# A change to a kernel

A Trainium2 kernel in Tile. Each change is traced through the code before it is run; then its result is given, and at the end why.

## The inputs

From the reference program:

~~~python
D_MODEL = 2048
BATCH = 1
SEQ = 512
DEPTH = 1
HEAD_DIM = 128
N_HEADS_TOTAL = D_MODEL // HEAD_DIM
N_HEADS_A = N_HEADS_TOTAL // 2
N_HEADS_B = N_HEADS_TOTAL - N_HEADS_A
DIFF_QK_DIM = HEAD_DIM // 2
WIDTH_A = N_HEADS_A * HEAD_DIM
WIDTH_B = N_HEADS_B * HEAD_DIM
MIX_WIDTH = WIDTH_A + WIDTH_B
IN_PROJ_WIDTH = 3 * WIDTH_A + 3 * WIDTH_B
DILATED_PATTERNS = ((128, 1), (512, 4), (2048, 16))
D_FF = -(-8 * D_MODEL // (3 * 256)) * 256
ROPE_THETA = 10000.0
RMS_EPS = 1e-6
Q_BLOCK = 128
kernel_name = "hymba_dilated_diffattn_swiglu_block"
_drawn_inputs = setup_inputs
def setup_inputs(seed: int = 0) -> dict:
    key = jax.random.key(seed)
    ks = jax.random.split(key, 20)
    f32 = jnp.float32
    def nrm(k, shape, scale):
        return jax.random.normal(k, shape, f32) * scale
    def gain(k):
        return 1.0 + nrm(k, (DEPTH, D_MODEL), 0.05)
    x = jax.random.normal(ks[0], (BATCH, SEQ, D_MODEL), f32)
    c = jax.random.normal(ks[1], (BATCH, D_MODEL), f32)
    offset = jax.random.randint(ks[2], (BATCH, 1), 0, 4096, dtype=jnp.int32)
    positions = offset + jnp.arange(SEQ, dtype=jnp.int32)[None, :]
    return {
        "x": x,
        "c": c,
        "positions": positions,
        "w_ada": nrm(ks[3], (DEPTH, D_MODEL, 6 * D_MODEL), 0.5 * D_MODEL ** -0.5),
        "b_ada": nrm(ks[4], (DEPTH, 6 * D_MODEL), 0.02),
        "g_pre_attn": gain(ks[5]),
        "w_in": nrm(ks[6], (DEPTH, D_MODEL, IN_PROJ_WIDTH), D_MODEL ** -0.5),
        "g_out_a": 1.0 + nrm(ks[7], (DEPTH, HEAD_DIM), 0.05),
        "lambda_q1": nrm(ks[8], (DEPTH, DIFF_QK_DIM), 0.1),
        "lambda_k1": nrm(ks[9], (DEPTH, DIFF_QK_DIM), 0.1),
        "lambda_q2": nrm(ks[10], (DEPTH, DIFF_QK_DIM), 0.1),
        "lambda_k2": nrm(ks[11], (DEPTH, DIFF_QK_DIM), 0.1),
        "g_subln_b": 1.0 + nrm(ks[12], (DEPTH, HEAD_DIM), 0.05),
        "w_out": nrm(ks[13], (DEPTH, MIX_WIDTH, D_MODEL), MIX_WIDTH ** -0.5),
        "g_post_attn": gain(ks[14]),
        "g_pre_ffn": gain(ks[15]),
        "w_gate": nrm(ks[16], (DEPTH, D_MODEL, D_FF), D_MODEL ** -0.5),
        "w_up": nrm(ks[17], (DEPTH, D_MODEL, D_FF), D_MODEL ** -0.5),
        "w_down": nrm(ks[18], (DEPTH, D_FF, D_MODEL), D_FF ** -0.5),
        "g_post_ffn": gain(ks[19]),
    }
def setup_inputs(seed=0):
    import zlib
    import numpy as np
    out = dict(_drawn_inputs(seed))
    spreads = {}
    factors = {'g_pre_attn': 4.086,
     'g_out_a': 4.675,
     'lambda_q1': 5.218,
     'lambda_k1': 53.05,
     'lambda_q2': 64.0,
     'g_subln_b': 6.436,
     'g_post_attn': 3.52,
     'g_pre_ffn': 2.808,
     'g_post_ffn': 4.0,
     'lambda_k2': 8.0}
    for name, (base, spread) in spreads.items():
        noise = np.random.default_rng([zlib.crc32(name.encode()), seed]).standard_normal(out[name].shape)
        drawn = base * np.exp(spread * noise) if base else spread * noise
        out[name] = __import__('jax').numpy.asarray(drawn.astype(out[name].dtype))
    for name, factor in factors.items():
        out[name] = (out[name] * factor).astype(out[name].dtype)
    return out
~~~

## The kernel

This version passes the check below. Parts that the changes do not touch are left out, as marked.

~~~python
import math
import concourse.bass as bass
from concourse import mybir
F = mybir.dt.float32
R = mybir.dt.float32r
I32 = mybir.dt.int32
AF = mybir.ActivationFunctionType
OP = mybir.AluOpType
S, D, DFF = 512, 2048, 5632
KC = D // 128
EPS = 1e-6
SCALE_A = 128 ** -0.5
# ... lines 13 to 28 left out
def body(tc, t):
# ... lines 30 to 33 left out
    with ctx:
        cp = ctx.enter_context(tc.tile_pool(name="consts", bufs=1))
        up = ctx.enter_context(tc.tile_pool(name="units", bufs=1))
        wp = ctx.enter_context(tc.tile_pool(name="weights", bufs=3))
        sp = ctx.enter_context(tc.tile_pool(name="small", bufs=8))
        dp = ctx.enter_context(tc.tile_pool(name="spill", bufs=1, space=bass.MemoryType.DRAM))
        pp = ctx.enter_context(tc.tile_pool(name="psum", bufs=1, space=bass.MemoryType.PSUM))
        ctx.enter_context(tc.manual_schedule())
        def U(tag, shape, dt=F, name=None):
            return up.tile(shape, dt, tag=tag, name=name or tag)
        def PS(b, shape=(128, 512)):
            return pp.tile(list(shape), F, tag=f"b{b}", name=f"b{b}")
        cst = cp.tile([128, 310], F, name="cst")
        ident, col, colg, c_in = cst[:, 0:128], cst[:, 128:288], cst[:, 288:294], cst[:, 294:310]
# ... lines 48 to 52 left out
        tabs = U("T0", [128, 4, 512], name="tabs")
# ... lines 54 to 231 left out
        def mm_x(ps, whi, wlo, ahi, alo, start, stop, **kw):
            pe.matmul(ps, ahi, whi, start=start, stop=False, **kw)
            pe.matmul(ps, ahi, wlo, start=False, stop=False, **kw)
            pe.matmul(ps, alo, whi, start=False, stop=stop, **kw)
# ... lines 236 to 251 left out
        steps = []
        def add(kind, src, mm, **kw):
            steps.append(dict(kind=kind, src=src, mm=mm, **kw))
            return len(steps) - 1
        from collections import defaultdict
        start_ev = defaultdict(list)
        pe_ev = defaultdict(list)
        mid_ev = defaultdict(list)
        post_ev = defaultdict(list)
        aux = defaultdict(list)
# ... lines 262 to 266 left out
        bank = {}
        V = {}
        QK = {}
        def proj_group_w(kcs, banks, key, korder=range(KC)):
# ... lines 271 to 274 left out
                def mm(hi, lo, half, j=j):
                    if j == 0 and half == 0:
                        for b in range(n):
                            bank[key, b] = PS(banks[b])
                    hi4 = hi.rearrange("p (k c) -> p k c", k=kcs)
                    lo4 = lo.rearrange("p (k c) -> p k c", k=kcs)
                    work = [(b, k) for b in range(n) for k in range(kcs)]
                    h = len(work) // 2
                    for b, k in (work[:h] if half == 0 else work[h:]):
                        kc = korder[j * kcs + k]
                        c = slice(128 * b, 128 * b + 128)
                        mm_w(bank[key, b], hi4[:, k, c], lo4[:, k, c], *hh(kc),
                             j == 0 and k == 0, j == ntile - 1 and k == kcs - 1)
# ... lines 288 to 292 left out
                def mm(hi, lo, half, j=j):
                    hi4 = hi.rearrange("p (k c) -> p k c", k=2)
                    lo4 = lo.rearrange("p (k c) -> p k c", k=2)
                    for tb in (0, 1) if half == 0 else (2, 3):
                        if j == 0:
                            bank[key, tb] = PS(banks[tb])
                        for k in range(2):
                            kc = 2 * j + k
                            mm_x(bank[key, tb], hi4[:, k, :], lo4[:, k, :],
                                 *hh(kc, slice(128 * tb, 128 * tb + 128)), kc == 0, kc == KC - 1)
# ... lines 303 to 307 left out
                def mm(hi, lo, half, j=j):
                    kc = KORDER2[j]
                    if j == 0 and half == 0:
                        for b in range(8):
                            bank[key, b] = PS(b)
                    if half == 0:
                        for tb in range(4):
                            mm_x(bank[key, tb], hi[:, 0:512], lo[:, 0:512], *hh(kc, slice(128 * tb, 128 * tb + 128)),
                                 j == 0, j == KC - 1)
                    else:
                        for b in range(4):
                            c = slice(512 + 128 * b, 640 + 128 * b)
                            mm_w(bank[key, 4 + b], hi[:, c], lo[:, c], *hh(kc), j == 0, j == KC - 1)
# ... lines 321 to 370 left out
        units = []
# ... lines 372 to 504 left out
        def place_unit(n, kind, head, qbs, hn, s):
            s0, s0b, s1, s1b, s2 = unit_stages(n, kind, head, qbs)
# ... lines 507 to 551 left out
        post_late = defaultdict(list)
# ... lines 553 to 555 left out
        post_end = defaultdict(list)
# ... lines 557 to 642 left out
        for part in range(2):
# ... lines 644 to 685 left out
        def a_head(h):
            bk = [0, 1] if h % 2 == 0 else [2, 3]
# ... lines 688 to 701 left out
        LR = ["R4", "R5", "R8", "R9", "R6", "R7", "R10", "R11"]
        KP_ORDER = [4, 5, 6, 7, 0, 1, 2, 3]
        def mix_split(hf, kc):
# ... lines 705 to 709 left out
            hi, lo = mixhl[hf, kc // 8][:, kc % 8, :], mixhl[hf, 2 + kc // 8][:, kc % 8, :]
# ... lines 711 to 713 left out
        for hf in range(2):
            for r in range(2):
                for jj, kp in enumerate(KP_ORDER):
                    for cl in range(2):
                        cg = 2 * r + cl
                        def mm(hi, lo, half, hf=hf, r=r, jj=jj, kp=kp, cl=cl):
                            hi4 = hi.rearrange("p (k c) -> p k c", k=2)
                            lo4 = lo.rearrange("p (k c) -> p k c", k=2)
                            tb = half
                            if jj == 0:
                                bank["wo", hf, r, cl, tb] = PS(4 * r + 2 * cl + tb)
                            for k in range(2):
                                kc = 2 * kp + k
                                ts_ = slice(128 * tb, 128 * tb + 128)
                                mm_x(bank["wo", hf, r, cl, tb], hi4[:, k, :], lo4[:, k, :],
                                     mixhl[hf, kc // 8][:, kc % 8, ts_], mixhl[hf, 2 + kc // 8][:, kc % 8, ts_],
                                     jj == 0 and k == 0, jj == 7 and k == 1)
# ... lines 731 to 733 left out
        for jj, kp in enumerate(KP_ORDER):
            for k in range(2):
                kc = 2 * kp + k
                s = wsteps[0, 0, jj, 0]
                post_ev[(W0 - 3, W0 - 2, W0 - 1, W0)[jj] if jj < 4 else s - 4].append(lambda kc=kc: mix_split(0, kc))
                post_ev[wsteps[0, 1, jj, 0]].append(lambda kc=kc: mix_split(1, kc))
        SA = {}
        def sa(name, j, tb, lo):
            if name[0] == "E":
# ... lines 743 to 749 stand in the diff
            for gu in range(2):
                for kh in range(2):
                    for j in range(4):
                        def mm(hi, lo, half, hf=hf, gu=gu, kh=kh, j=j):
                            hi4 = hi.rearrange("p (k c) -> p k c", k=2)
                            lo4 = lo.rearrange("p (k c) -> p k c", k=2)
                            tb = half
                            if kh == 0 and j == 0:
                                bank["f0", hf, gu, tb] = PS(2 * gu + tb)
                            for k in range(2):
                                a = f"A{hf + 1}{kh + 1}"
                                mm_x(bank["f0", hf, gu, tb], hi4[:, k, :], lo4[:, k, :],
                                     sa(a, 2 * j + k, tb, 0), sa(a, 2 * j + k, tb, 1),
                                     kh == 0 and j == 0 and k == 0, kh == 1 and j == 3 and k == 1)
                        add("w", wgu[0, 2 * gu + kh, j], mm)
        F1 = len(steps)
        SLOTS = [("m1", "A11", "X"), ("P", "E1", "Y"), ("Q", "E2", "X"), ("Y2", "E4", "Y"), ("R", "E3", "X"),
                 ("m2", "A12", "W"), ("T", "A22", "X")]
        rawt, USE = {}, {}
        def s_bank(g, kind):
            return {"X": (0, 1) if g % 2 else (2, 3), "Y": (4, 5), "W": (6, 7)}[kind]
        for g in range(1, 11):
            for name, a, bk in SLOTS:
                for j in range(4):
                    def mm(hi, lo, half, g=g, name=name, a=a, bk=bk, j=j):
                        hi4 = hi.rearrange("p (k c) -> p k c", k=2)
                        lo4 = lo.rearrange("p (k c) -> p k c", k=2)
                        tb = half
                        first = name in ("m1", "P", "m2") and j == 0
                        if first:
                            bank["s", g, bk, tb] = PS(s_bank(g, bk)[tb])
                        for k in range(2):
                            mm_x(bank["s", g, bk, tb], hi4[:, k, :], lo4[:, k, :],
                                 sa(a, 2 * j + k, tb, 0), sa(a, 2 * j + k, tb, 1),
# ... lines 784 to 822 stand in the diff
        def ada_use(n, ch, half):
            def go(raw):
                ada_dot(raw, half, red[:, 2 + n, half, ch:ch + 1])
            return go
        silud = dp.tile([128, 2048], F, name="silud")
# ... lines 828 to 835 left out
        rowd = dp.tile([2, 16, 128], F, name="rowd")
        def ada_row(n, b):
            which = n - 2
            r = red[:, 2 + n, 0, :]
            def go_dve():
                dve.tensor_tensor(r, r, red[:, 2 + n, 1, :], op=OP.add)
                dve.tensor_tensor(r, r, cslice(6 + 2 * which), op=OP.add)
                dve.tensor_tensor(r, r, cslice(7 + 2 * which), op=OP.mult)
# ... lines 844 to 854 stand in the diff
            return go_dve, go_pe, load
        for i in range(W0, W0 + NW):
            dve_cost[i] += 0.6
        for i, c in dve_late.items():
            dve_cost[i] += c
        todo = [(hn, k, h, qbs) for hn, (k, h) in enumerate(order)
                for qbs in (((0,), (1,), (2,), (3,)) if k == "B" else ((0, 1), (2,), (3,)))]
        ada_todo = [(n, ch, hf) for n in (2, 0, 1) for ch in range(16) for hf in range(2)]
# ... lines 863 to 880 left out
        for i in range(W0 + 60):
# ... lines 882 to 905 left out
            while ada_todo and i < W0 + 46 and i >= 1 and t_dve + 1.14 <= t_end + (M_ADA if i < W0 else M_ADAW) and \
                    t_dma + 1.45 <= t_end + M_DMA and len(aux[i]) < NAUX:
                t_dma += 1.45
                n, ch, hf = ada_todo.pop(0)
# ... lines 910 to 915 left out
                elif n == 2 and ch == 15 and hf:
                    row = ada_row(2, 6)
                    post_end[i].append(row[0])
                    mid_ev[i + 2].insert(0, row[1])
                    rows_todo.append(row[2])
            if rows_todo and scored is not None and i > scored:
                start_ev[i].append(rows_todo.pop())
            t_pe = t_end
        for h in range(4, 8):
            place_late(h, h + 8, W0 + 1 + (h - 4))
        assert not todo and not rq and not rows_todo, (len(todo), len(rq))
        assert not ada_todo
# ... lines 928 to 943 stand in the diff
        XU = {0: "P1", 1: "P4", 2: "P1", 3: "P4"}
        def wo_alloc(hf):
            for tb in (2 * hf, 2 * hf + 1):
                HF["u", tb] = U(UU[tb], [128, 2048], name=f"u{tb}")
                HF["ss", tb] = sp.tile([128, 8], F, name="wss", tag="wss", bufs=4)
        def wo_xload(hf):
            for tb in (2 * hf, 2 * hf + 1):
                HF["x", tb] = U(XU[tb], [128, 2048], name=f"x{tb}")
                sync.dma_start(HF["x", tb], xtok[tb])
        def wo_evac(hf, r, cl, tl_):
            tb = 2 * hf + tl_
            cg = 2 * r + cl
            ps = bank["wo", hf, r, cl, tl_]
# ... lines 957 to 959 left out
        def rstd(ss, n):
            if n > 1:
                dve.reduce_sum(ss[:, 5:6], ss[:, 0:n], axis=mybir.AxisListType.X)
                src = ss[:, 5:6]
            else:
                src = ss[:, 0:1]
            dve.tensor_scalar(ss[:, 6:7], src, 1.0 / D, EPS, op0=OP.mult, op1=OP.add)
            pool.tensor_tensor(ss[:, 7:8], ss[:, 6:7], mhalf[:, 0:1], op=OP.pow)
# ... lines 968 to 983 left out
        def h2_tr(hf, i, b):
            st = {}
            def go_pe():
# ... lines 987 to 992 left out
            def go_v():
                ps = st["p"]
# ... lines 995 to 1002 left out
                for k in range(2):
                    a = f"A{hf + 1}{k + 1}"
                    hi, lo = SA[a, 0][:, i, :], SA[a, 1][:, i, :]
# ... lines 1006 to 1009 left out
        class Pieces:
            def __init__(self):
                self.free = []
            def add(self, *pieces):
                self.free += pieces
            def get(self, only=None):
                for n, p in enumerate(self.free):
                    if only is None or p[0] in only:
                        return self.free.pop(n)
                return None
        stage, rawp = Pieces(), Pieces()
        def cut(tag, name, n=2):
            v = U(tag, [128, n, 1024], name=name)
            return [(tag, v[:, k, :]) for k in range(n)]
        def v3(p, a):
            return p[1].rearrange("p (a c) -> p a c", a=a)
        esum = {}
        def e_load(j):
            if j < 8:
                p = stage.get()
                sync.dma_start(v3(p, 4), h2d[j])
                esum[j] = p
        def e_sums(j):
            h, e = v3(esum[j], 4), stage.get()
            o = v3(e, 4)
            dve.tensor_tensor(o[:, 0, :], h[:, 2, :], h[:, 3, :], op=OP.subtract)
            dve.tensor_tensor(o[:, 1, :], o[:, 0, :], h[:, 0, :], op=OP.subtract)
            dve.tensor_tensor(o[:, 2, :], h[:, 0, :], h[:, 2, :], op=OP.subtract)
# ... lines 1038 to 1071 stand in the diff
            for tb in range(2):
                g, dst = bank["f0", hf, 0, tb], v3(p, 2)[:, tb, :]
                act.activation(dst, g, AF.Sigmoid)
                dve.tensor_tensor(dst, dst, g, op=OP.mult)
        def f0_up(hf):
            for tb in range(2):
                dst = v3(ffn["f0", hf], 2)[:, tb, :]
                dve.tensor_tensor(dst, dst, bank["f0", hf, 1, tb], op=OP.mult)
        def s_copy(g, what, bk):
            p = ffn[g, what] = stage.get()
# ... lines 1082 to 1097 left out
        def s_act2a(g):
            tmp = ffn[g, "c21"] = stage.get()
            for tb in range(2):
                act.activation(v3(tmp, 2)[:, tb, :], bank["s", g, "X", tb], AF.Sigmoid)
                dve.tensor_tensor(v3(tmp, 2)[:, tb, :], v3(tmp, 2)[:, tb, :], bank["s", g, "X", tb], op=OP.mult)
        def s_act2b(g):
            tmp, y = ffn[g, "c21"][1], ffn.pop((g, "y1"))
            dve.tensor_tensor(tmp, tmp, y[1], op=OP.mult)
            stage.add(y)
        def stage_alloc(n):
            if n == 0:
                stage.add(*cut("P6", "stage6"))
                sb = U("SB", [128, 1024], name="stageb")
# ... lines 1111 to 1131 stand in the diff
            at(4).append(lambda g=g: s_copy(g, "s1", "X"))
            at(8).append(lambda g=g: s_copy(g, "y1", "Y"))
            at(12).append(lambda g=g: s_copy(g, "u2", "X"))
            at(16).append(lambda g=g: s_comb(g, "u2", "Y", OP.subtract))
            at(20).append(lambda g=g: s_copy(g, "u3", "X"))
            at(21).append(lambda g=g: s_c22(g))
            at(24).append(lambda g=g: s_comb(g, "s1", "W", OP.add))
            at(25).append(lambda g=g: s_act1(g))
# ... lines 1140 to 1162 stand in the diff
                wloads.pop(0)
                rawp_of[g, n, j] = p
                rawt[g, n, j] = p[1]
                sync.dma_start(p[1], wgu[g, q, j])
        def w_sums(e):
            for g in range(1, 11):
                k = e - F1 - 28 * (g - 1)
                for j in range(4):
                    if k - j == -4:
# ... lines 1172 to 1179 stand in the diff
            p = e + 2
# ... lines 1181 to 1202 stand in the diff
            post_ev[w1 + 1 + i // 2].append(lambda cl=cl, tl_=tl_: wo_evac(0, 0, cl, tl_))
        start_ev[w1 + 4].append(lambda: wo_xload(0))
        b1 = wsteps[1, 0, 0, 0]
        for i, (cl, tl_) in enumerate([(0, 0), (0, 1), (1, 0), (1, 1)]):
            post_ev[b1 + i // 2].append(lambda cl=cl, tl_=tl_: wo_evac(0, 1, cl, tl_))
        post_ev[b1 + 2].append(lambda: [rstd(HF["ss", tb], 4) for tb in (0, 1)])
        post_ev[b1 + 3].append(lambda: wo_res(0))
        post_ev[b1 + 4].append(lambda: wo_res(1))
        post_ev[b1 + 5].append(lambda: rstd(HF["ss", 0], 1))
        post_ev[b1 + 6].append(lambda: (wo_norm(0), rstd(HF["ss", 1], 1)))
# ... lines 1213 to 1220 left out
        for i, (cl, tl_) in enumerate([(0, 0), (0, 1), (1, 0), (1, 1)]):
# ... lines 1222 to 1224 left out
        for i, (cl, tl_) in enumerate([(0, 0), (0, 1), (1, 0), (1, 1)]):
            post_ev[b1].append(lambda cl=cl, tl_=tl_: wo_evac(1, 1, cl, tl_))
        post_ev[b1 + 1].append(lambda: [rstd(HF["ss", tb], 4) for tb in (2, 3)])
        post_ev[b1 + 2].append(lambda: wo_res(2))
        post_ev[b1 + 3].append(lambda: (wo_res(3), rstd(HF["ss", 2], 1)))
        post_ev[b1 + 4].append(lambda: (wo_norm(2), rstd(HF["ss", 3], 1)))
        post_ev[b1 + 5].append(lambda: (wo_norm(3), h2_alloc(1)))
        for i in range(8):
            a, b = h2_tr(1, i, 4 + i % 4)
# ... lines 1234 to 1258 stand in the diff
            queue.append(("w", i))
            for j in range(len(aux[i])):
                queue.append(("a", i, j))
        cons = []
        for i in range(-LA, NSTEP):
            if i + LA < NSTEP and i + LA >= 0 and steps[i + LA]["src"] is not None:
                cons.append(("w", i + LA))
            if i >= 0:
                for j in range(len(aux[i])):
                    cons.append(("a", i, j))
        raws = {}
# ... lines 1270 to 1282 stand in the diff
                sync.dma_start(w, src)
                raws[it] = w
                ptr[0] += 1
        def take(it):
            assert cons[used[0]] == it, (cons[used[0]], it)
            used[0] += 1
            return raws.pop(it)
        hl = {}
        def do_hi(i):
            if i < NSTEP:
                raw = take(("w", i)) if steps[i]["src"] is not None else steps[i]["prov"]()
                hi = wp.tile([128, 1024], R, name="w_hi", tag="hi", bufs=3)
# ... lines 1295 to 1298 left out
        def do_lo(i):
            if i < NSTEP:
                raw, hi = hl[i]
                lo = wp.tile([128, 1024], R, name="w_lo", tag="lo", bufs=3)
# ... lines 1303 to 1348 left out
                p1_load_ada(s + 3)
                p1_load_w(s + 3)
        pump_loads()
        for i in range(4):
            late_load(i)
# ... lines 1354 to 1360 stand in the diff
            early = W0 <= i < W0 + 16
            if early:
                do_hi(i + LA)
                do_lo(i + LA)
            for _, f in sorted(pe_ev[i], key=lambda z: z[0]):
# ... lines 1366 to 1368 left out
            s = steps[i]
# ... lines 1370 to 1388 left out
            for j, (src, f) in enumerate(aux[i]):
                f(take(("a", i, j)))
                pump_loads()
            w_free(i)
            w_sums(i)
# ... lines 1394 to 1421 stand in the diff
    A = lambda n: np.asarray(inp[n])
    con = np.ascontiguousarray
    arr = {}
    x = A("x")[0]
    arr["xtok"] = con(x.reshape(4, 128, 2048))
    arr["positions"] = con(A("positions").reshape(1, 512))
    arr["lam"] = con(np.concatenate([A("lambda_q1"), A("lambda_k1"), A("lambda_q2"), A("lambda_k2")], 0))
    wa = A("w_ada")[0]
    ba = A("b_ada")[0]
# ... lines 1431 to 1464 left out
    tiles = []
# ... lines 1466 to 1482 left out
    vgrp(2048 + 512)
    arr["win"] = con(np.concatenate(tiles, 0))
    arr["wout"] = con(A("w_out")[0].reshape(8, 2, 128, 4, 512).transpose(3, 0, 2, 1, 4)).reshape(4, 8, 128, 1024)
    gu = np.empty((11, 2, 2, 4, 128, 2, 512), f32)
# ... lines 1487 to 1493 stand in the diff
    import concourse.bacc as bacc
    import concourse.tile as tile
    from concourse.bass_utils import run_bass_kernel_spmd
    nc = bacc.Bacc("TRN2", target_bir_lowering=False, num_devices=1)
# ... lines 1498 to 1507 left out
~~~

## The check

Each version is built for the chip and then run in the instruction-level simulator with its race detector on. The run must end, and the outputs must be finite and agree with the reference within bounds. A version can fail by a data race, a semaphore race, a deadlock, NaN or inf, wrong values, a read of memory that it has not written, or a refusal by the build. The simulator fills memory that was never written with NaN and refuses most reads of bytes that still belong to an earlier tile. Tile gives a tile its slot at its first write; tiles of one tag take their slots in the order in which the code first writes them, while other ready work may be reordered; a deadlock over slots is found when the kernel is built. The race detector takes semaphore waits and drains, with what follows from them, as order. Queue order serves between TensorE's matmuls and transposes, except in the row-tile case below; on another engine it does not order a compute instruction's write after an earlier compute instruction's read, whatever the distance. It also counts as data races, when nothing orders them, two engines on one PSUM bank and 32-partition quadrant, reads included; two matmuls from different row tiles of one tiling mode into one bank and quadrant; and two Pool instructions in which different Q7 cores both read or both write the same 16 partitions, the cores being counted from each operand's start partition. A wait on an engine's compute instruction covers its earlier compute instructions. Most reads of SBUF or PSUM bytes last written under another tensor's name are refused, padding included.

## Change 1, to the kernel above

~~~diff
--- before.py
+++ after.py
@@ -743,7 +743,8 @@
                 e = SA[name[0], lo, j // 2]
                 return e[:, j % 2, int(name[1]) - 1, 128 * tb:128 * tb + 128]
             return SA[name, lo][:, j, 128 * tb:128 * tb + 128]
-        act2d = dp.tile([22, 128, 2, 512], F, name="act2d")
+        ACOMBO = {"A11": 0, "A12": 1, "A22": 2, "E1": 3, "E3": 4, "E2": 5, "E4": 6}
+        acts = dp.tile([7, 11, 128, 2, 2, 256], F, name="acts")
         wgu = t["wgu"]
         F0 = len(steps)
         for hf in range(2):
@@ -784,39 +785,43 @@
                                  first and k == 0, j == 3 and k == 1, skip_group_check=True)
                     add("s", None, mm, prov=lambda g=g, name=name, j=j: rawt[g, USE[name], j])
         D0 = len(steps)
-        wd = t["wdown"]
-        acthl, actf = {}, {}
-        def act_load(n):
-            if n < 88:
-                u = actu[n // 2 % 2][:, n % 2, :, :]
-                sync.dma_start(u, act2d[n % 22])
-                actf[n] = u
-        for cg in range(4):
-            for jj in range(22):
-                def mm(hi, lo, half, cg=cg, jj=jj):
-                    if jj == 0 and half == 0:
-                        for tb in range(4):
-                            bank["d", cg, tb] = PS(4 * (cg % 2) + tb)
-                    hi4 = hi.rearrange("p (k c) -> p k c", k=2)
-                    lo4 = lo.rearrange("p (k c) -> p k c", k=2)
-                    ahi, alo = acthl[cg, jj]
-                    for tb in (2 * half, 2 * half + 1) if half in (0, 1) else (half - 2,):
-                        for k in range(2):
-                            ts_ = slice(128 * tb, 128 * tb + 128)
-                            mm_x(bank["d", cg, tb], hi4[:, k, :], lo4[:, k, :], ahi[:, k, ts_], alo[:, k, ts_],
-                                 jj == 0 and k == 0, jj == 21 and k == 1)
-                def prep(part, cg=cg, jj=jj):
-                    src = actf[22 * cg + jj]
-                    if part == 0:
-                        hl_ = U(("R6", "R7", "R10")[(22 * cg + jj) % 3], [128, 4, 512], R, name="acthl")
-                        ahi, alo = hl_[:, 0:2, :], hl_[:, 2:4, :]
-                        act.activation(ahi, src, AF.Copy)
-                        acthl[cg, jj] = (ahi, alo)
-                    else:
-                        ahi, alo = acthl[cg, jj]
-                        dve.tensor_tensor(alo, src, ahi.bitcast(F), op=OP.subtract)
-                        act_load(22 * cg + jj + 3)
-                add("w", wd[cg, jj], mm, prep=prep)
+        wds = t["wds"]
+        DB = {"X": (0, 1), "Y": (4, 5), "Z": (2, 3), "W": (6, 7)}
+        DP = {"m1": ("A11", "X"), "P": ("E1", "Y"), "R": ("E3", "Z"), "Y2": ("E4", "W"),
+              "Q": ("E2", "X"), "m2": ("A12", "Y"), "T": ("A22", "Z")}
+        DUSE = {"m1": "C", "P": "C", "Q": "C", "T": "C", "R": "B12", "Y2": "B22", "m2": "B21"}
+        dseq, dpos = [], {}
+        for c in range(2):
+            seq = []
+            if c == 0:
+                seq += [("m1", 0), ("m1", 1), ("P", 0), ("m1", 2), ("P", 1), ("R", 0), ("Y2", 0), ("R", 1), ("Y2", 1)]
+            else:
+                seq += [("m1", 0), ("m1", 1), ("P", 0), ("R", 0), ("Y2", 0), ("m1", 2), ("P", 1), ("R", 1), ("Y2", 1)]
+            for j in range(2, 11):
+                seq += [("m1", j + 1)] * (j < 10) + [("P", j), ("R", j), ("Y2", j)]
+            for j in range(11):
+                seq += [("Q", j), ("m2", j)]
+            seq += [("T", j) for j in range(11)]
+            for name, j in seq:
+                dpos[c, name, j] = D0 + len(dseq)
+                dseq.append((c, name, j))
+        atile, draw = {}, {}
+        for c, name, j in dseq:
+            def mm(hi, lo, half, c=c, name=name, j=j):
+                a, bk = DP[name]
+                hi4 = hi.rearrange("p (k c) -> p k c", k=2)
+                lo4 = lo.rearrange("p (k c) -> p k c", k=2)
+                at = atile[c, name, j]
+                tb = half
+                first = j == 0 and name not in ("Q", "T")
+                if first:
+                    bank["d", c, name, tb] = PS(DB[bk][tb])
+                ps = bank["d", c, {"Q": "m1", "T": "R"}.get(name, name), tb]
+                for k in range(2):
+                    ts_ = slice(128 * tb, 128 * tb + 128)
+                    mm_x(ps, hi4[:, k, :], lo4[:, k, :], at[:, 0, k, ts_], at[:, 1, k, ts_],
+                         first and k == 0, j == 10 and k == 1, skip_group_check=True)
+            add("d", None, mm, prov=lambda c=c, name=name, j=j: draw[c, DUSE[name], j])
         NSTEP = len(steps)
         adar = t["adar"]
         GTG = {}
@@ -844,11 +849,11 @@
             def go_pe():
                 ps = PS(b, (128, 128))
                 pe.transpose(ps[0:16, :], r, ident)
-                row = tabs[0:16, 3, 0:128] if n == 2 else U("P3", [16, 128], name="row")
+                row = tabs[0:16, 3, 0:128] if n == 2 else U("R7", [16, 128], name="row")
                 act.activation(row, ps[0:16, :], AF.Copy)
                 act.dma_start(rowd[which], row)
             def load():
-                GTG[which] = U("P2" if which == 0 else "R11", [128, 4, 512], name=f"gtg{which}")
+                GTG[which] = U("P2" if which == 0 else "R5", [128, 4, 512], name=f"gtg{which}")
                 src = rowd[which]
                 act.dma_start(GTG[which].rearrange("p a n -> p (a n)"), bass.AP(
                     tensor=src.tensor, offset=src.offset, ap=[[0, 128], [1, 2048]]))
@@ -928,16 +933,21 @@
         ada_todo = [(3, ch, hf) for ch in range(16) for hf in range(2)]
         start_ev[W0 + 50].append(lambda: [act.dma_start(silud[:, 1024 * h:1024 * h + 1024], silu_h[h]) for h in range(2)])
         def silu_back():
-            v = U("P0", [128, 2048], name="silu_back")
+            v = U("R1", [128, 2048], name="silu_back")
             sync.dma_start(v, silud)
             silu_h[:] = [v[:, 0:1024], v[:, 1024:2048]]
-        start_ev[D0].append(silu_back)
-        for i, (n, ch, hf) in enumerate(ada_todo):
-            aux[D0 + 2 + i].append((adar[n, ch, hf], ada_use(n, ch, hf)))
-        row = ada_row(3, 3)
-        post_late[D0 + 34].append(row[0])
-        mid_ev[D0 + 35].insert(0, row[1])
-        start_ev[D0 + 36].append(row[2])
+        start_ev[D0 + 8].append(silu_back)
+        dots = {}
+        gtf_at = ([dpos[0, "Y2", j] for j in (7, 8, 9)] + [dpos[0, "m2", j] for j in range(4, 11)] +
+                  [dpos[0, "T", j] for j in range(11)] + [dpos[1, "Y2", j] for j in (1, 3, 5, 7, 9)] +
+                  [dpos[1, "m2", j] for j in range(1, 7)])
+        for i, (n, ch, hf) in zip(gtf_at, ada_todo, strict=True):
+            dots[i] = (n, ch, hf)
+        row = ada_row(3, 7)
+        gtf_end = gtf_at[-1]
+        post_end[gtf_end + 1].append(row[0])
+        mid_ev[gtf_end + 2].insert(0, row[1])
+        start_ev[gtf_end + 3].append(row[2])
         x2d = dp.tile([4, 128, 2048], F, name="x2d")
         HF = {}
         UU = {0: "P0", 1: "P3", 2: "P0", 3: "P3"}
@@ -1038,34 +1048,67 @@
             dve.tensor_tensor(o[:, 3, :], h[:, 1, :], o[:, 1, :], op=OP.add)
             stage.add(esum[j])
             esum[j] = e
+        def e_hi(j):
             if ("E", 0, 0) not in SA:
                 for lo, tags in enumerate((LR[4:], ("P2", "P5", "P0", "P3"))):
                     for m in range(4):
                         SA["E", lo, m] = U(tags[m], [128, 2, 4, 256], R, name=f"e{lo}{m}")
-            act.activation(SA["E", 0, j // 2][:, j % 2], o, AF.Copy)
+            act.activation(SA["E", 0, j // 2][:, j % 2], v3(esum[j], 4), AF.Copy)
         def e_lo(j):
             hi, lo = SA["E", 0, j // 2][:, j % 2], SA["E", 1, j // 2][:, j % 2]
             dve.tensor_tensor(lo, v3(esum[j], 4), hi.bitcast(F), op=OP.subtract)
             stage.add(esum.pop(j))
+        actv = {}
         def act_tr(g, half, src, banks):
             st = {}
             def go_pe():
                 a = v3(src(), 2)
-                for n in range(2):
-                    st[n] = ps = PS(banks[n], (128, 2, 256))
-                    for f in range(2):
+                for f in range(2):
+                    st[f] = ps = PS(banks[f], (128, 2, 256))
+                    for n in range(2):
                         for tl_ in range(2):
                             c = 128 * (2 * n + f)
-                            pe.transpose(ps[:, f, 128 * tl_:128 * tl_ + 128], a[:, tl_, c:c + 128], ident)
+                            pe.transpose(ps[:, n, 128 * tl_:128 * tl_ + 128], a[:, tl_, c:c + 128], ident)
             def go_v():
                 stage.add(src())
-                p = stage.get()
-                v = v3(p, 4)
-                for n in range(2):
-                    act.activation(v[:, 2 * n:2 * n + 2, :], st[n], AF.Copy)
-                    act.dma_start(act2d[2 * g + n][:, :, 256 * half:256 * half + 256], v[:, 2 * n:2 * n + 2, :])
+                p = actv[g, f"v{half}"] = stage.get()
+                for f in range(2):
+                    act.activation(v3(p, 4)[:, 2 * f:2 * f + 2, :], st[f], AF.Copy)
+            return go_pe, go_v
+        def act_e(g, which):
+            e = actv[g, f"e{which}"] = stage.get()
+            e2, a, b = v3(e, 2), v3(actv[g, "v0"], 2), v3(actv[g, "v1"], 2)
+            if which == 0:
+                dve.tensor_tensor(e2[:, 0, :], b[:, 0, :], b[:, 1, :], op=OP.subtract)
+                dve.tensor_tensor(e2[:, 1, :], a[:, 0, :], b[:, 0, :], op=OP.subtract)
+            else:
+                dve.tensor_tensor(e2[:, 0, :], v3(actv[g, "e0"], 2)[:, 0, :], a[:, 0, :], op=OP.subtract)
+                dve.tensor_tensor(e2[:, 1, :], a[:, 1, :], e2[:, 0, :], op=OP.add)
+        APART = {"v0": (0, 0, 2), "v1": (2, 1, 1), "e0": (3, 0, 2), "e1": (5, 0, 2)}
+        def act_hi(g, what):
+            p, h = actv[g, what], stage.get()
+            c0, a, n = APART[what]
+            act.activation(v3(h, 2)[:, a:a + n, :].bitcast(R), v3(p, 2)[:, a:a + n, :], AF.Copy)
+            actv[g, what + "h"] = h
+        def act_lo(g, what):
+            p, h = v3(actv[g, what], 2), v3(actv[g, what + "h"], 2)
+            c0, a, n = APART[what]
+            p, h = p[:, a:a + n, :], h[:, a:a + n, :]
+            dve.tensor_tensor(p.bitcast(R), p, h, op=OP.subtract)
+        def act_out(g, what):
+            c0, a, n = APART[what]
+            for part, w in enumerate((what + "h", what)):
+                p = actv.pop((g, w))
+                sync.dma_start(acts[c0:c0 + n, g, :, part].rearrange("c p k t -> p c k t"),
+                               p[1].rearrange("p (c k t) -> p c k t", c=2, k=2)[:, a:a + n])
                 stage.add(p)
-            return go_pe, go_v
+        def act_parts(g, at):
+            post_end[at].append(lambda: act_e(g, 0))
+            post_end[at + 1].append(lambda: act_e(g, 1))
+            for n, what in enumerate(("e0", "e1", "v0", "v1")):
+                post_end[at + 2 + 3 * n].append(lambda what=what: act_hi(g, what))
+                post_end[at + 3 + 3 * n].append(lambda what=what: act_lo(g, what))
+                start_ev[at + 4 + 3 * n].append(lambda what=what: act_out(g, what))
         ffn = {}
         def f0_gate(hf):
             p = ffn["f0", hf] = stage.get()
@@ -1111,21 +1154,26 @@
                 stage.add(("SB", sb))
             else:
                 stage.add(*cut("T0", "stage0"))
+                p1_ = cut("P1", "raw1")
+                stage.add(p1_[0])
+                rawp.add(p1_[1])
         post_ev[F0 + 2].append(lambda: stage_alloc(0))
         post_ev[F0 + 9].append(lambda: f0_gate(0))
         post_ev[F0 + 16].append(lambda: stage_alloc(1))
         post_ev[F0 + 17].append(lambda: f0_up(0))
         post_ev[F0 + 25].append(lambda: f0_gate(1))
         post_ev[F0 + 33].append(lambda: f0_up(1))
-        for hf, at in ((0, F0 + 19), (1, F0 + 35)):
+        for hf, at in ((0, F0 + 32), (1, F0 + 36)):
             a, b = act_tr(0, hf, lambda hf=hf: ffn["f0", hf], (6, 7))
             pe_ev[at].append((0, a))
             post_ev[at].append(b)
+        act_parts(0, F0 + 36)
         for j in range(8):
-            at = F0 + 17 + 5 * j // 2
+            at = F0 + 16 + 5 * j // 2
             start_ev[at - 3].append(lambda j=j: e_load(j))
             post_end[at].append(lambda j=j: e_sums(j))
-            post_end[at + 1].append(lambda j=j: e_lo(j))
+            post_end[at + 1].append(lambda j=j: e_hi(j))
+            post_end[at + 2].append(lambda j=j: e_lo(j))
         for g in range(1, 11):
             b0 = F1 + 28 * (g - 1)
             at = lambda k: post_ev[b0 + k]
@@ -1140,23 +1188,23 @@
             last = g == 10
             at(28).append(lambda g=g: s_act2a(g))
             at(29).append(lambda g=g: s_act2b(g))
-            a, b = act_tr(g, 0, lambda g=g: ffn[g, "s1"], (4, 5))
-            pe_ev[b0 + 28].append((0, a))
-            post_ev[b0 + 28].append(b)
+            a, b = act_tr(g, 0, lambda g=g: ffn[g, "s1"], (6, 7))
+            pe_ev[b0 + 27].append((0, a))
+            post_ev[b0 + 27].append(b)
             a, b = act_tr(g, 1, lambda g=g: ffn[g, "c21"], (6, 7))
-            k = 30 if last else 32
-            pe_ev[b0 + k].append((0, a))
-            post_ev[b0 + k].append(b)
+            pe_ev[b0 + 31].append((0, a))
+            post_ev[b0 + 31].append(b)
+            act_parts(g, b0 + 31)
         rawp_of = {}
         wloads = sorted((F1 + 28 * (g - 1) + at + j, F1 + 28 * (g - 1) + end + j, g, n, q, j)
                         for g in range(1, 11) for n, q, at, end in
-                        (("P", 2, -8, -5), ("B11", 0, -6, -4), ("B22", 3, -1, 2), ("R", 2, 6, 9), ("B21", 1, 14, 16))
+                        (("P", 2, -8, -5), ("B11", 0, -6, -4), ("B22", 3, -1, 2), ("R", 2, 6, 11), ("B21", 1, 14, 16))
                         for j in range(4))
         USE.update({"m1": "B11", "P": "P", "Q": "P", "Y2": "B22", "R": "R", "m2": "B21", "T": "P"})
         def w_load(e):
             while wloads and wloads[0][0] <= e:
                 at, end, g, n, q, j = wloads[0]
-                p = rawp.get(("R2", "R8", "P1", "P4") if g == 10 and n in ("P", "B21") else None)
+                p = rawp.get()
                 if p is None:
                     assert end > e, (e, wloads[0])
                     return
@@ -1172,8 +1220,9 @@
                         pool.dma_start(rawt[g, "P", j], wgu[g, 0, j], accum_op=OP.add)
                     elif k - j == 4:
                         dve.tensor_tensor(rawt[g, "P", j], rawt[g, "P", j], rawt[g, "B22", j], op=OP.add)
-                    elif k - j == 7:
-                        pool.dma_start(rawt[g, "P", j], wgu[g, 1, j], accum_op=OP.add)
+                    elif k - j == 20:
+                        dve.tensor_tensor(rawt[g, "P", j], rawt[g, "P", j], rawt[g, "B21", j], op=OP.add)
+                        rawp.add(rawp_of.pop((g, "B21", j)))
                     elif k - j == 10:
                         pool.dma_start(rawt[g, "R", j], wgu[g, 3, j], accum_op=OP.add)
         def w_free(e):
@@ -1181,22 +1230,86 @@
             if F1 <= p < D0:
                 g, r = divmod(p - F1, 28)
                 k, j = divmod(r, 4)
-                if SLOTS[k][0] not in ("P", "Q"):
+                if SLOTS[k][0] not in ("P", "Q", "m2"):
                     rawp.add(rawp_of.pop((g + 1, USE[SLOTS[k][0]], j)))
         actu = []
         def raw_lend(n):
             for _ in range(n):
                 w = wp.tile([128, 1024], F, name="w_lent", tag="raw", bufs=NRAW)
                 rawp.add(("raw", w))
-        post_end[F0 + 20].append(lambda: rawp.add(*cut("P1", "raw1"), *cut("P4", "raw4")))
+        post_end[F0 + 17].append(lambda: rawp.add(*cut("P4", "raw4")))
         post_end[F1 - 4].append(lambda: raw_lend(3))
         post_end[F1 - 3].append(lambda: raw_lend(1))
         post_end[F1].append(lambda: rawp.add(*cut("R2", "raw2"), *cut("R8", "raw8")))
-        def d_begin():
-            actu.extend(U(u, [128, 2, 2, 512], name="actf") for u in ("P2", "P5"))
-            for n in range(3):
-                act_load(n)
-        post_end[D0 - 6].append(d_begin)
+        apool = Pieces()
+        post_end[D0 - 7].append(lambda: apool.add(*cut("R0", "a0"), *cut("R4", "a4"), *cut("R6", "a6")))
+        post_end[D0 - 7].append(lambda: rawp.add(*[p for u in ("R10", "R11", "P2", "P5") for p in cut(u, "raw" + u)]))
+        draw_of, dots_of, a_of = {}, {}, {}
+        dloads = []
+        for c in range(2):
+            for j in range(11):
+                dloads += [(dpos[c, "m1", j] - 7, dpos[c, "m1", j] - 4, c, "C", 0, j),
+                           (dpos[c, "P", j] - 8, dpos[c, "P", j] - 5, c, "B12", 1, j),
+                           (dpos[c, "R", j] - 8, dpos[c, "R", j] - 5, c, "B22", 3, j),
+                           (dpos[c, "m2", j] - 7, dpos[c, "m2", j] - 4, c, "B21", 2, j)]
+        dloads += [(i - 5, i - 2, 2, "dot", 0, i) for i in dots]
+        dloads.sort()
+        aloads = [(i - 5, *dseq[i - D0]) for i in range(D0, NSTEP)]
+        STAGE_RAW = ("P6", "T0", "SB", "P1")
+        XTAGS = ("P1", "P4", "R2", "R8")
+        def d_load(e):
+            while aloads and aloads[0][0] <= e:
+                c, name, j = aloads[0][1:]
+                p = apool.get()
+                assert p is not None, (e, aloads[0])
+                aloads.pop(0)
+                a_of[c, name, j] = p
+                v = p[1].rearrange("p (h k t) -> p h k t", h=2, k=2)
+                sync.dma_start(v, acts[ACOMBO[DP[name][0]], j])
+                atile[c, name, j] = v.bitcast(R)
+            while dloads and dloads[0][0] <= e:
+                at, end, c, n, q, j = dloads[0]
+                p = None
+                if c == 1 and n == "C":
+                    p = rawp.get([u for u in ("raw", "R10", "R11", "P2", "P5", *STAGE_RAW) if u not in XTAGS])
+                elif c == 1:
+                    p = rawp.get(XTAGS)
+                if p is None:
+                    p = rawp.get()
+                if p is None:
+                    assert end > e, (e, dloads[0], len(apool.free))
+                    break
+                dloads.pop(0)
+                draw_of[c, n, j] = p
+                draw[c, n, j] = p[1]
+                sync.dma_start(p[1], adar[dots[j]] if n == "dot" else wds[c, q, j])
+        def d_sums(e):
+            def add_(a, b):
+                dve.tensor_tensor(draw[a], draw[a], draw[b], op=OP.add)
+            if e in dots:
+                ada_use(*dots[e])(draw[2, "dot", e])
+                rawp.add(draw_of.pop((2, "dot", e)))
+            for c in range(2):
+                for j in range(11):
+                    if e == dpos[c, "P", j] - 4:
+                        add_((c, "C", j), (c, "B12", j))
+                    if e == dpos[c, "R", j] - 4:
+                        add_((c, "B12", j), (c, "B22", j))
+                    if e == dpos[c, "Y2", j]:
+                        add_((c, "C", j), (c, "B22", j))
+                        rawp.add(draw_of.pop((c, "B22", j)))
+                    if e == dpos[c, "R", j]:
+                        rawp.add(draw_of.pop((c, "B12", j)))
+                    if e == dpos[c, "m2", j]:
+                        add_((c, "C", j), (c, "B21", j))
+                        rawp.add(draw_of.pop((c, "B21", j)))
+                    if e == dpos[c, "T", j] - 2:
+                        rawp.add(draw_of.pop((c, "C", j)))
+            if e - 1 >= D0:
+                apool.add(a_of.pop(dseq[e - 1 - D0]))
+        def d_more():
+            rawp.add(*stage.free)
+            stage.free = []
         w1 = wsteps[0, 1, 0, 0]
         post_ev[w1].insert(0, lambda: wo_alloc(0))
         for i, (cl, tl_) in enumerate([(0, 0), (0, 1), (1, 0), (1, 1)]):
@@ -1234,25 +1347,62 @@
             pe_ev[b1 + 8 + i].append((0, a))
             post_ev[b1 + 8 + i].append(b)
         out = t["out"]
-        def d_alloc():
-            for tb in range(4):
-                HF["du", tb] = U(f"R{tb}", [128, 4, 512], name=f"du{tb}")
-                HF["dss", tb] = sp.tile([128, 8], F, name="dss", tag="wss", bufs=4)
-        def d_evac(cg, tb):
-            ps = bank["d", cg, tb]
-            u = HF["du", tb][:, cg, :]
-            act.activation(u, ps, AF.Square, accum_out=HF["dss", tb][:, cg:cg + 1])
-            if cg == 0:
-                dve.tensor_copy(u, ps)
-            else:
-                dve.tensor_tensor(u, ps, GTG[1][:, cg, :], op=OP.mult)
-        def d_gain(tb):
-            u = HF["du", tb][:, 0, :]
-            dve.tensor_tensor(u, u, GTG[1][:, 0, :], op=OP.mult)
+        DU = ("R3", "R9", "P0", "P3")
+        def du(c, q, tb):
+            t_ = 2 * (q // 2) + tb
+            if ("du", t_) not in HF:
+                HF["du", t_] = U(DU[t_], [128, 4, 512], name=f"du{t_}")
+                HF["dss", t_] = sp.tile([128, 8], F, name="dss", tag="wss", bufs=4)
+            return HF["du", t_][:, 2 * c + q % 2, :]
+        def d_copy(c, q, name):
+            for tb in range(2):
+                act.activation(du(c, q, tb), bank["d", c, name, tb], AF.Copy)
+        def d_comb(c, q, name, op, tbs=(0, 1)):
+            for tb in tbs:
+                dve.tensor_tensor(du(c, q, tb), du(c, q, tb), bank["d", c, name, tb], op=op)
+        def d_c12(c):
+            for tb in range(2):
+                dve.tensor_tensor(du(c, 1, tb), bank["d", c, "Y2", tb], du(c, 3, tb), op=OP.add)
+        sq = {}
+        def d_sq(c, q, tbs=(0, 1)):
+            if "t" not in sq:
+                sq["t"] = U("R7", [128, 4, 512], name="sq")
+            for tb in tbs:
+                t_, cg = 2 * (q // 2) + tb, 2 * c + q % 2
+                act.activation(sq["t"][:, tb, :], du(c, q, tb), AF.Square, accum_out=HF["dss", t_][:, cg:cg + 1])
+        def d_gain(c, q, tbs=(0, 1)):
+            for tb in tbs:
+                u = du(c, q, tb)
+                dve.tensor_tensor(u, u, GTG[1][:, 2 * c + q % 2, :], op=OP.mult)
+        for c in range(2):
+            p = dpos
+            post_ev[p[c, "m1", 10] + 1].append(lambda c=c: d_copy(c, 0, "m1"))
+            post_ev[p[c, "P", 10] + 1].append(lambda c=c: d_copy(c, 3, "P"))
+            post_ev[p[c, "Y2", 10] + 1].append(lambda c=c: d_c12(c))
+            post_ev[p[c, "R", 10] + 1].append(lambda c=c: d_comb(c, 3, "R", OP.subtract))
+            post_ev[p[c, "Q", 10] + 1].append(lambda c=c: (d_copy(c, 2, "m1"), d_comb(c, 1, "m1", OP.subtract)))
+            post_ev[p[c, "m2", 10] + 1].append(lambda c=c: d_comb(c, 0, "m2", OP.add))
+            post_ev[p[c, "m2", 10] + 2].append(lambda c=c: d_comb(c, 3, "m1", OP.subtract))
+            post_ev[p[c, "m2", 10] + 3].append(lambda c=c: (d_sq(c, 0), d_sq(c, 1)))
+            post_ev[p[c, "m2", 10] + 4].append(lambda c=c: d_sq(c, 3))
+            if c == 0:
+                post_ev[p[c, "T", 10] + 1].append(lambda c=c: d_comb(c, 2, "R", OP.add))
+                post_ev[p[c, "T", 10] + 2].append(lambda c=c: d_sq(c, 2))
+        for n, (c, q) in enumerate(((0, 0), (0, 1), (0, 2), (0, 3))):
+            post_end[gtf_end + 8 + 2 * n].append(lambda c=c, q=q: d_gain(c, q))
+        for n, q in enumerate((0, 1, 3)):
+            post_end[dpos[1, "m2", 10] + 5 + n].append(lambda q=q: d_gain(1, q))
         def d_out(tb, c0, n):
             u = HF["du", tb].rearrange("p c n -> p (c n)")[:, c0:c0 + n]
             dve.scalar_tensor_tensor(u, u, HF["dss", tb][:, 7:8], HF["x2", tb][:, c0:c0 + n], op0=OP.mult, op1=OP.add)
             (act if tb == 3 and (c0 // n) % 2 else sync).dma_start(out[tb][:, c0:c0 + n], u)
+        def x2_load(tb):
+            HF["x2", tb] = U(XTAGS[tb], [128, 2048], name=f"x2_{tb}")
+            sync.dma_start(HF["x2", tb], x2d[tb])
+        for tb in range(4):
+            start_ev[dpos[1, "T", 0] + 1 + tb].append(lambda tb=tb: x2_load(tb))
+        for tb in range(2):
+            post_end[NSTEP - 4].append(lambda tb=tb: rstd(HF["dss", tb], 4))
         LA = 2
         queue = []
         for i, s in enumerate(steps):
@@ -1270,13 +1420,8 @@
         ptr = [0]
         used = [0]
         NRAW = 4
-        gate = [False]
-        def open_gate():
-            gate[0] = True
-            pump_loads()
-        post_end[D0 - 6].append(open_gate)
         def pump_loads():
-            while ptr[0] < len(cons) and ptr[0] < used[0] + NRAW and (gate[0] or cons[ptr[0]][1] < D0):
+            while ptr[0] < len(cons) and ptr[0] < used[0] + NRAW:
                 it = cons[ptr[0]]
                 w = wp.tile([128, 1024], F, name="w_raw", tag="raw", bufs=NRAW)
                 src = steps[it[1]]["src"] if it[0] == "w" else aux[it[1]][it[2]][0]
@@ -1354,7 +1499,7 @@
         for i in range(LA):
             do_hi(i)
             do_lo(i)
-        NLAST = 3
+        NLAST = 2
         for i in range(NSTEP):
             for f in start_ev[i]:
                 f()
@@ -1394,28 +1539,23 @@
             w_load(i)
             for f in post_end[i]:
                 f()
-            if i == D0 + 5:
-                d_alloc()
-            r, k = divmod(i - D0, 22)
-            if 1 <= r and i >= D0 and k < 2:
-                for tb in (2 * k, 2 * k + 1):
-                    d_evac(r - 1, tb)
-            k = i - D0 - 66
-            if i - D0 in (46, 48, 50, 52):
-                d_gain((i - D0 - 46) // 2)
-            if k in (10, 12, 14, 16):
-                tb = (k - 10) // 2
-                HF["x2", tb] = U(LR[tb], [128, 2048], name=f"x2_{tb}")
-                sync.dma_start(HF["x2", tb], x2d[tb])
+            d_sums(i)
+            d_load(i)
+            if i == D0 + 15:
+                d_more()
         last = range(NSTEP - NLAST, NSTEP)
-        for tb in range(4):
+        for tb in range(2):
+            for q in range(2):
+                d_out(tb, 1024 * q, 1024)
+        for tb in range(2):
             for i in last:
-                steps[i]["mm"](*hl[i], 2 + tb)
-            d_evac(3, tb)
-            rstd(HF["dss", tb], 4)
-            n = 512 if tb == 3 else 1024
-            for q in range(2048 // n):
-                d_out(tb, n * q, n)
+                steps[i]["mm"](*hl[i], tb)
+            d_comb(1, 2, "R", OP.add, (tb,))
+            d_sq(1, 2, (tb,))
+            rstd(HF["dss", 2 + tb], 4)
+            d_gain(1, 2, (tb,))
+            for q in range(4):
+                d_out(2 + tb, 512 * q, 512)
 def prepare(inp):
     import numpy as np
     f32 = np.float32
@@ -1487,7 +1627,8 @@
     for n, k in enumerate(("w_gate", "w_up")):
         gu[:, n] = A(k)[0].reshape(4, 2, 2, 128, 11, 512).transpose(4, 2, 0, 3, 1, 5)
     arr["wgu"] = gu.reshape(11, 4, 4, 128, 1024)
-    arr["wdown"] = con(A("w_down")[0].reshape(22, 2, 128, 4, 512).transpose(3, 0, 2, 1, 4)).reshape(4, 22, 128, 1024)
+    wd = A("w_down")[0].reshape(11, 2, 2, 128, 2, 2, 512).transpose(4, 2, 5, 0, 3, 1, 6)
+    arr["wds"] = con(wd).reshape(2, 4, 11, 128, 1024)
     return arr
 def kernel(**inputs):
     import numpy as np
~~~

### Trace

1. The hunks, in order.
 - `act2d` becomes `acts` [7,11,128,2,2,256] in DRAM, indexed through `ACOMBO`.
 - The down projection (88 `prep` steps) becomes a seven-product scheme per column half `c`. It uses `DB` banks 0-7, `DP`, `DUSE`, `dseq` and `dpos`.
 - `ada_row` tiles move to R7 and R5, `silu_back` to R1, and the 32 dots to `gtf_at`.
 - `e_hi` is split from `e_sums`. `act_tr` swaps its loops and keeps SBUF pieces; `act_e`, `act_hi`, `act_lo` and `act_out` are new.
 - P1 is split between `stage` and `rawp`, and activation events move.
 - `w_sums` and `w_free` change the B21 handling: a DVE add replaces a Pool accumulating DMA.
 - `apool`, `d_load`, `d_sums` and `d_more` are new.
 - The evacuation is new: `du`, `d_copy`, `d_comb`, `d_c12`, `d_sq`, `d_gain`, `x2_load`.
 - The load gate is removed and `NLAST` becomes 2. The tail is rewritten, and `prepare` builds `wds` instead of `wdown`.

2. Weight layout. `reshape(11, 2, 2, 128, 2, 2, 512).transpose(4, 2, 5, 0, 3, 1, 6)` gives c = column half, q = 2f + column quarter, then g, p, n, 512. So q=0 is B11, q=1 B12, q=2 B21 and q=3 B22. Rows are 512g+256n+128f+p. `act_tr` transposes columns `128 * (2 * n + f)` into `ps[:, n, ...]` of `st[f]`, which is the same row rule. The loads name C:0, B12:1, B22:3, B21:2. These agree.

3. Activation layout. `v0` is token half 0, with index 0 = A11 (f=0) and 1 = A12. `v1` holds A21 and A22. `act_e` gives e0 = (A21-A22, A11-A21) = (E1, E3) and e1 = (E1-A11, A12+E2) = (E2, E4). `APART` puts v0 at combos 0-1, v1 index 1 at combo 2, e0 at 3-4 and e1 at 5-6, which is `ACOMBO`. `act_out` writes part 0 from the hi piece and part 1 from the lo residue; `at[:, 0, k]` and `at[:, 1, k]` read them back so.

4. Is the weight sum for each product right when it is split? m1 uses C=B11. At P-4, `add_((c, "C", j), (c, "B12", j))` makes C=B11+B12. Hand run for c=0: m1,0 is position 0 and P,0 position 2, so the add falls at the end of step D0-2. The look-ahead is `LA = 2`, and m1,0 is split in that same step, ahead of `d_sums`. A middle case: m1,5 is at 17 and P,5 at 22, so the add is at 18, after the split at 15. R at R-4 gets B12+B22; Y2 uses B22; then at Y2, C gains B22 for Q. At m2, C gains B21 for T, and Q was split two steps before it ran. All four sums are as `DUSE` needs.

5. Algebra needed of the evacuation. With X = B12+B22:
 - m1 + Q = (A21-A22)(B11+X) - A11·X.
 - m1+Q+R+T = A21·B11+A22·B21 = C21.
 - m1+m2 = C11.
 - P-R-(m1+Q) = A21·B12+A22·B22 = C22.
 - P+Y2-(m1+Q) = A11·B12+A12·B22 = C12, with no R in it.

6. PSUM groups. Q continues in m1's bank X (0,1) and T in R's bank Z (2,3). Both have `first` false, so they add where bits are set, as the Trainium skill's PSUM page states for a matmul without `first_mm`. The copy of m1 sits at `dpos[m1,10]+1`. Y (4,5) goes from P to a fresh m2 tile, W (6,7) holds Y2. Each token block has its own bank, so no group clears another's bits.

7. Does the evacuation order match step 5? Positions for c=0: nine initial entries, then four per j for j=2..9, which reaches 41; j=10 has no m1. So P,10 = 41, R,10 = 42, Y2,10 = 43, Q,0 = 44. The events are:
 - `post_ev[p[c, "P", 10] + 1]` = 42: `d_copy(c, 3, "P")`, so du3 = P.
 - `post_ev[p[c, "R", 10] + 1]` = 43: `d_comb(c, 3, "R", OP.subtract)`, so du3 = P-R.
 - `post_ev[p[c, "Y2", 10] + 1]` = 44: `d_c12(c)`, which reads `bank["d", c, "Y2", tb], du(c, 3, tb)` and adds, so du1 = Y2+P-R.

 The registration lists Y2 before R, but each goes under its own step key, and step 43 runs before step 44. Both instructions are DVE accesses to the same `du` tile, whose dependencies keep the traced order.

8. Does a later event put R back into quarter 1? The only later arithmetic on it before gain and normalisation is `d_comb(c, 1, "m1", OP.subtract)`, giving Y2+P-R-(m1+Q). The surplus is -R = -(A11-A21)(B12+B22), a full-size product. For c=1 the sequence also ends P,10, R,10, Y2,10, so the same happens. Quarter 3 is still P-R-(m1+Q), which is correct. Output rows of token blocks 0 and 1, columns 512-1023 and 1536-2047, are therefore wrong. Their squares also enter `dss` for those rows, so normalisation of the other columns shifts as well.

9. Remaining places, briefly. The dot count is 3+7+11+5+6 = 32, equal to the 16×2 `ada_todo`, so `strict=True` holds. `d_c12` has one PSUM input and one SBUF input, legal on VectorE. GpSimd touches no PSUM in the new lines. The `act_out` stores and `d_load` reads of `acts` go under one DRAM tile; g=10's parts start at F1+28·9+31 = D0+3 and the last store is issued near D0+16. The first read of j=10 is P or m1 j=10, m1,10 being at 37, loaded at 32, so it follows.

10. Slots: could a rebind deadlock? R0 and R4 join `apool` at D0-7, and R4 is first written near D0-3, while A22 is read to D0-1. Which tag holds A22 is in left-out lines. R6, R10, R11, P2 and P5 held E operands, last used at D0-9 (the R product, E3), so those are clear. `x2_load` takes the XTAGS after the c=1 weight pieces on them; the piece choice prefers other tags for C, with a fallback. Neither gives a shown cycle.

11. Weighing. The order in step 7 is fixed by printed keys and holds on every schedule: C12 is formed from P-R instead of P. The values stay finite. The slot question in step 10 would be met earlier, at build, but is only possible. The forecast is finite outputs outside the bounds.

Verdict before the run: it gives wrong values (chance of passing: 4 in 100).

### Result

The version deadlocked.

~~~text
DeadlockException: Deadlock detected!
Tile row_15879 (needed by I-15880, InstActivation from kernel.py::853) is waiting for a slot of tag 'R7' of pool 'units' (bufs=1); all of that tag's slots are held by sq_14576.
If the tiles on a line above must be live at the same time, raise bufs= for their tag or give some of them another tag.
  line 1645, in kernel: with tile.TileContext(nc) as tc:
~~~

## Trying a fix

The message says `row_15879`, written by the Activation at line 853, waits for tag 'R7' while `sq_14576` holds its one slot. `d_sq` makes that tile once, behind `if "t" not in sq:`, first at `dpos[0, "m2", 10] + 3`, and writes it again for c=1 and in the tail. The change also put `row` on R7, at `gtf_end + 2`, the step of (1, m2, 7). So `row` waits for a release that needs `d_sq` writes traced after it. Step 10 missed this. The repair here ends `sq` before `row`; nothing reads its contents, so a new tile for each `d_sq` call suffices, with no further tag. Separately, steps 7 and 8 hold: `d_c12` takes P-R. R's subtraction must follow it, and bank Z stays untouched until T.

~~~diff
--- before.py
+++ after.py
@@ -1366,6 +1366,5 @@
         sq = {}
         def d_sq(c, q, tbs=(0, 1)):
-            if "t" not in sq:
-                sq["t"] = U("R7", [128, 4, 512], name="sq")
+            sq["t"] = U("R7", [128, 4, 512], name="sq")
             for tb in tbs:
                 t_, cg = 2 * (q // 2) + tb, 2 * c + q % 2
@@ -1380,5 +1379,5 @@
             post_ev[p[c, "P", 10] + 1].append(lambda c=c: d_copy(c, 3, "P"))
             post_ev[p[c, "Y2", 10] + 1].append(lambda c=c: d_c12(c))
-            post_ev[p[c, "R", 10] + 1].append(lambda c=c: d_comb(c, 3, "R", OP.subtract))
+            post_ev[p[c, "Y2", 10] + 2].append(lambda c=c: d_comb(c, 3, "R", OP.subtract))
             post_ev[p[c, "Q", 10] + 1].append(lambda c=c: (d_copy(c, 2, "m1"), d_comb(c, 1, "m1", OP.subtract)))
             post_ev[p[c, "m2", 10] + 1].append(lambda c=c: d_comb(c, 0, "m2", OP.add))
~~~

The c=0 `sq` tiles end before `row`, and the c=1 ones begin only after its store, so R7 passes along in traced order. The space is unchanged. `d_c12` now reads plain P at Y2,10+1, and R leaves quarter 3 one step later, well before T,0 adds to bank Z. The main risk is a later slot fault that this one hid: R5 for `gtg`, or a c=1 C piece on a tag that `x2_load` takes. A pass is the likelier outcome. Chance of passing: 77 in 100.

The patched version passed the check.

The run confirms the two edits together: the build completes, and the values agree with the reference. Neither edit was tested alone, and the patched version was not run on a chip. The patch cures the slot cycle and keeps every part of the change. It gives up one freedom: the c=1 `d_sq` writes now wait until the store of `row` has released R7. R's subtraction moves from step 43 to 45, one step after `d_c12` at 44.

## Why change 1 failed

A slot of a `bufs=1` tag stays taken until its tile's last access in the trace, so where `tc.manual_schedule()` fixes the order, a different tile of that tag must not be first written between two accesses of one tile on the same engine. The rule comes from the message and the code. Before the change `row` was on `P3`, the `Square` outputs went into the `du` tiles themselves, and the `acthl` tiles on R7 were made afresh, one for every third step of the down projection.

Counted from D0, `row` is written at step 136, between the squares at 68, 69 and 78 and those at 145, 146 and in the tail.

The second fault has a rule of its own: an accumulator that another result takes at an intermediate value must not be advanced before that read. `d_c12` needs quarter 3 while it is P alone. The old down projection formed each column group from one product and had no such intermediate value.

On a chip. The build stops while the instructions are being ordered, so no program exists and nothing reaches a chip.

The trace in hindsight. Step 10 went wrong: it asked "could a rebind deadlock?" of `R0`, `R4`, `R6`, `R10`, `R11`, `P2`, `P5` and XTAGS, never of `R7`, and closed with "Neither gives a shown cycle". Step 1 had noted that the `ada_row` tiles move to R7 and R5, but listed `d_sq` without its tag.

The wrong-value fault of steps 7 and 8 is sound by the printed keys. The patched version does not have it, since it subtracts R at 45, after `d_c12` at 44. How the failing version's values would have come out was not run. Step 11 ranked the slot question as only possible; this one was certain, and met first, at build.

To carry over. When a change gives a tile a new tag in a `bufs=1` pool, list every tile of that tag with its first write and last access as step numbers. Look especially at tiles cached in a dict and reused across a whole phase.
